# A change to a kernel

A Trainium2 kernel in Tile. Each change is traced through the code before it is run; then its result is given, and at the end why.

## The inputs

From the reference program:

~~~python
D_MODEL = 1024
BATCH = 1
SEQ = 256
DEPTH = 2
GRID_W = 64
CTX_LEN = 256
ROPE_BASE = 10000.0
CONV_K = 5
CHUNK = 64
Q_BLOCK = 128
EPS = 1e-6
N_BRANCH = 4
BRANCH_W = D_MODEL // 2
DIFF_H = 4
DIFF_HD = 64
DIFF_QK = DIFF_H * 2 * DIFF_HD
DIFF_V = DIFF_H * 2 * DIFF_HD
ML_H = 4
ML_DK = 64
ML_DV = 128
ML_QK = 2 * ML_H * ML_DK
ML_V = ML_H * ML_DV
ML_GATES = 4 * ML_H
MLA_H = 4
MLA_Q_RANK = 384
MLA_KV_RANK = 256
MLA_NOPE = 64
MLA_ROPE = 32
MLA_V = 128
SSD_H = 8
SSD_P = 64
SSD_G = 2
SSD_N = 64
D_INNER = SSD_H * SSD_P
SSD_XBC = D_INNER + 2 * SSD_G * SSD_N
SSD_DT = 2 * SSD_H
D_FF = 4 * D_MODEL
DN_ALPHA = (2 * DEPTH) ** 0.25
DN_BETA = (8 * DEPTH) ** -0.25
IN_SPLITS = (DIFF_QK, DIFF_QK, DIFF_V,
             ML_QK, ML_V, ML_V, ML_GATES,
             MLA_Q_RANK, MLA_KV_RANK, MLA_ROPE,
             D_INNER, SSD_XBC, SSD_DT)
IN_COLS = sum(IN_SPLITS)
kernel_name = 'hybrid_gated_diffusion_block'
~~~

The reference program's inputs, by name, type and shape:

~~~text
x: float32 [1, 256, 1024]
c: float32 [1, 1024]
ctx: float32 [1, 256, 1024]
c_ctx: float32 [1024]
w_mod: float32 [2, 1024, 6144]
b_mod: float32 [2, 6144]
w_in: float32 [2, 1024, 5056]
diff_lambda: float32 [2, 4, 64]
diff_subln: float32 [2, 128]
ml_conv_w: float32 [2, 5, 512]
ml_conv_b: float32 [2, 512]
ml_gate_b: float32 [2, 4, 4]
ml_norm: float32 [2, 512]
mla_q_norm: float32 [2, 384]
mla_kv_norm: float32 [2, 256]
mla_w_uq: float32 [2, 384, 384]
mla_w_ukv: float32 [2, 256, 768]
ssd_conv_w: float32 [2, 5, 768]
ssd_conv_b: float32 [2, 768]
ssd_dt_bias: float32 [2, 2, 8]
ssd_a_log: float32 [2, 2, 8]
ssd_d: float32 [2, 8]
ssd_norm: float32 [2, 512]
w_gate: float32 [2, 4, 1024, 1024]
b_gate: float32 [2, 4, 1024]
w_branch: float32 [2, 4, 512, 1024]
w_o: float32 [2, 1024, 1024]
ln1_g: float32 [2, 1024]
ln1_b: float32 [2, 1024]
w_up: float32 [2, 1024, 4096]
b_up: float32 [2, 4096]
w_down: float32 [2, 4096, 1024]
b_down: float32 [2, 1024]
ln2_g: float32 [2, 1024]
ln2_b: float32 [2, 1024]
~~~

## The kernel

This version passes the check below. Parts that the changes do not touch are left out, as marked.

~~~python
import math
from contextlib import ExitStack
import numpy as np
import concourse.bass as bass
import concourse.tile as tile
from concourse import mybir
from concourse._compat import with_exitstack
F32 = mybir.dt.float32
F32R = mybir.dt.float32r
AF = mybir.ActivationFunctionType
ALU = mybir.AluOpType
AX = mybir.AxisListType
PSUM = bass.MemoryType.PSUM
DRAM = bass.MemoryType.DRAM
P = 128
D = 1024
KT = D // P
T = 512
NT = T // P
CTX = 256
L = 2
EPS = 1e-6
ALPHA = (2 * L) ** 0.25
PRIO = 2500
C_BMOD, C_BGATE, C_BUP, C_BDOWN, C_CW, C_CB, C_SUB, C_MLN, C_QN, C_KVN, C_SSN, C_SSD = (
    0, 48, 80, 112, 120, 170, 180, 181, 185, 188, 190, 194)
NC_COLS = 198
R_GB, R_AL = 0, 32
NR = 56
FM_MLQ, FM_MLK, FM_X, FM_B, FM_C, FM_O, FM_Z, FM_Q, FM_K = 0, 2, 4, 8, 9, 10, 14, 18, 22
K_ID, K_MF, K_MB, K_DC, K_DS, K_QC, K_QS, K_E2, K_LS, K_LM, K_GM, K_SG = (
    0, 128, 256, 384, 640, 896, 1152, 1408, 1472, 1600, 1728, 1740)
NK = 1764
class Kern:
    def __init__(self, ctx, tc, ap, dbg=None):
        self.tc, self.nc, self.ap, self.dbg = tc, tc.nc, ap, dbg
        nc = tc.nc
        pool = lambda name, bufs, **kw: ctx.enter_context(tc.tile_pool(name=name, bufs=bufs, **kw))
        self.cst = pool("cst", 1)
        self.raw = pool("raw", 3)
        self.wsp = pool("wsp", 3)
        self.hp = pool("hp", 1)
        self.brp = pool("brp", 3)
        self.accp = pool("accp", 1)
        self.dtp = pool("dtp", 4)
        self.vp = pool("vp", 4)
        self.lp = pool("lp", 17)
        self.tp = pool("tp", 8)
        self.sp = pool("sp", 6)
        self.gp = pool("gp", 1)
        self.mm_ps = pool("mm_ps", 2, space=PSUM)
        self.o_ps = pool("o_ps", 1, space=PSUM)
        self.mx_ps = pool("mx_ps", 5, space=PSUM)
        self.bg, self.bg_every, self.bg_n = [], 1, 0
        self.dram = pool("dramp", 1, space=DRAM)
    def dump(self, name, ap):
        if self.dbg is not None:
            self.dbg(self.nc, name, ap)
    def big(self, dt=F32):
        return self.lp.tile([P, 512], dt, tag="L", name="L")
    def tmp(self, shape=(P, 512), dt=F32):
        return self.tp.tile(list(shape), dt, tag="T", name="T")
    def dt_(self):
        return self.dtp.tile([P, 512], F32, tag="D", name="D")
    def ops(self):
        return self.o_ps.tile([P, 512], F32, tag="O", name="O")
    def small(self, n, dt=F32, p=P):
        return self.sp.tile([p, n], dt, tag="s%d" % n, name="s%d" % n)
    def mm(self):
        return self.mm_ps.tile([P, 512], F32, tag="mm", name="mm")
    def mx(self):
        return self.mx_ps.tile([P, 512], F32, tag="mx", name="mx")
    def br(self, dt=F32R):
        return self.brp.tile([P, 4, 512], dt, tag="br", name="br")
    def soon(self):
        return self.tc.high_priority(offset=PRIO)
    def load(self, src, n):
        nc = self.nc
        self.bg_n += 1
        if self.bg and self.bg_n % self.bg_every == 0:
            self.bg.pop(0)()
        raw = self.raw.tile([P, 1024], F32, tag="raw", name="raw")
        hi = self.wsp.tile([P, 1024], F32R, tag="whi", name="whi")
        lo = self.wsp.tile([P, 1024], F32R, tag="wlo", name="wlo")
        nc.sync.dma_start(raw[:, :n], src)
        with self.soon():
            nc.scalar.activation(hi[:, :n], raw[:, :n], AF.Copy)
            nc.vector.tensor_sub(lo[:, :n], raw[:, :n], hi[:, :n].bitcast(F32))
        return hi, lo
    def split(self, src, hi, lo):
        self.nc.scalar.activation(hi, src, AF.Copy)
        self.nc.vector.tensor_sub(lo, src, hi.bitcast(F32))
    def three(self, ps, a, b, first, last):
        mm = self.nc.tensor.matmul
        mm(ps, a[0], b[0], start=first, stop=False)
        mm(ps, a[0], b[1], start=False, stop=False)
        mm(ps, a[1], b[0], start=False, stop=last)
    def fm(self, w, off, rhs, ps, first=True, last=True, m=P):
        n = len(rhs)
        for k in range(n):
            s = slice(off + k * m, off + (k + 1) * m)
            self.three(ps, (w[0][:, s], w[1][:, s]), rhs[k], first and k == 0, last and k == n - 1)
    def tm(self, src, n, kper, lhs, toks, use):
        ps = {}
        nk = len(lhs)
        def step(c):
            if c == 0:
                ps.update({t: self.mx() for t in toks})
            w = self.load(src(c), kper * n)
            for k in range(kper):
                s = slice(k * n, (k + 1) * n)
                kk = c * kper + k
                for t in toks:
                    ts_ = slice(t * P, (t + 1) * P)
                    self.three(ps[t][:, :n], (lhs[kk][0][:, ts_], lhs[kk][1][:, ts_]),
                               (w[0][:, s], w[1][:, s]), kk == 0, kk == nk - 1)
            if c == nk // kper - 1:
                for t in toks:
                    use(t, ps[t])
        return [lambda c=c: step(c) for c in range(nk // kper)]
    def tm2(self, src, kper, lhs, toks, use):
        nk = len(lhs)
        for half in range(2):
            ps = {t: self.mm() for t in toks[::2]}
            for c in range(nk // kper):
                w = self.load(src(half, c), kper * 256)
                for k in range(kper):
                    s = slice(k * 256, (k + 1) * 256)
                    kk = c * kper + k
                    for t in toks:
                        ts_ = slice(t * P, (t + 1) * P)
                        o = (t % 2) * 256
                        self.three(ps[t - t % 2][:, o:o + 256], (lhs[kk][0][:, ts_], lhs[kk][1][:, ts_]),
                                   (w[0][:, s], w[1][:, s]), kk == 0 and t % 2 == 0, kk == nk - 1 and t % 2 == 1)
            for t in toks:
                use(t, half, ps[t - t % 2][:, (t % 2) * 256:(t % 2) * 256 + 256])
    def tr(self, out, in_):
        self.nc.tensor.transpose(out, in_, self.ident[: in_.shape[0], : in_.shape[0]])
    def rsqrt(self, out, in_, eps, scale=1.0):
        nc = self.nc
        n = in_.shape[-1]
        t = self.small(n)
        nc.vector.tensor_scalar(t, in_, scale, eps, op0=ALU.mult, op1=ALU.add)
        nc.gpsimd.tensor_tensor(out, t, self.mhalf[:, 0:1].to_broadcast([P, n]), op=ALU.pow)
    def ln_sums(self, x, st, q):
        self.nc.vector.bn_stats(st[:, q, :], x[:, q * 256:(q + 1) * 256])
    def ln_stats(self, xs, toks, sums=None):
        nc = self.nc
        out = {}
        for x, t in zip(xs, toks):
# ... lines 151 to 157 left out
            nc.vector.bn_aggr(mv, st)
            rs = self.small(1)
            self.rsqrt(rs, mv[:, 1:2], EPS)
            out[t] = mv, rs
        return out
    def ln_bst(self):
        return self.sp.tile([P, 4, 6], F32, tag="bst", name="bst")
    def ln_norm(self, x, toks, stats=None):
# ... lines 166 to 168 left out
        for t in toks:
            xt = x(t)
            mv, rs = stats[t]
            nm = self.small(1)
            nc.vector.scalar_tensor_tensor(nm, mv[:, 0:1], -1.0, rs, op0=ALU.mult, op1=ALU.mult)
            xn[t] = [self.tmp(), self.tmp()]
            nc.vector.tensor_scalar(xn[t][0], xt[:, 0:512], mv[:, 0:1], rs[:, 0:1], op0=ALU.subtract, op1=ALU.mult)
            nc.scalar.activation(xn[t][1], xt[:, 512:1024], AF.Identity, bias=nm, scale=rs)
        return xn
    def ln_mod(self, xn, s, col_sc, col_sh, l, hdst, ks=range(KT), bank=None):
        nc = self.nc
        c = slice(s * CTX, (s + 1) * CTX)
        for k in ks:
            ps = (bank or self.mx)()
            for t in (2 * s, 2 * s + 1):
                self.tr(ps[:, t * P:(t + 1) * P], xn[t][k // 4][:, (k % 4) * P:(k % 4 + 1) * P])
            sc, sh = self.mod(l, col_sc + k, s), self.mod(l, col_sh + k, s)
            hi, lo = hdst[k][0][:, c], hdst[k][1][:, c]
            h32 = self.dt_()[:, c]
            if k % 2:
                nc.scalar.activation(h32, ps[:, c], AF.Identity, bias=sh, scale=sc)
                nc.scalar.activation(hi, h32, AF.Copy)
            else:
                nc.scalar.activation(hi, ps[:, c], AF.Identity, bias=sh, scale=sc)
                nc.vector.tensor_scalar(h32, ps[:, c], sc, sh, op0=ALU.mult, op1=ALU.add)
            nc.vector.tensor_sub(lo, h32, hi.bitcast(F32))
    def mod(self, l, c, s):
        return self.modt[l][:, c, s:s + 1]
    def setup(self):
        nc, ap = self.nc, self.ap
        cc = self.cst.tile([P, KT, 2], F32, name="cc")
        nc.sync.dma_start(cc, ap["cond"])
        th = self.cst.tile([P, KT, 2], F32, name="cth")
        nc.scalar.activation(th, cc, AF.Tanh, scale=0.5)
        nc.vector.scalar_tensor_tensor(th, th, 1.0, cc, op0=ALU.add, op1=ALU.mult)
        self.ct = self.cst.tile([P, KT, 32], F32, name="ct")
        nc.vector.memset(self.ct, 0.0)
        nc.vector.tensor_scalar(self.ct[:, :, 0:2], th, 0.5, None, op0=ALU.mult)
        self.mhalf = self.cst.tile([P, 1], F32, name="mhalf")
        nc.gpsimd.memset(self.mhalf, -0.5)
        self.ones = self.cst.tile([P, 2], F32, name="ones")
        nc.gpsimd.memset(self.ones, 1.0)
        self.modt = [self.cst.tile([P, 48, 2], F32, name="modt%d" % l) for l in range(L)]
        self.kc = self.cst.tile([P, NK], F32, name="kc")
# ... lines 213 to 215 left out
        self.cols = self.cst.tile([P, L, NC_COLS], F32, name="cols")
        nc.gpsimd.dma_start(self.cols, ap["cols"])
    def setup_rest(self):
# ... lines 219 to 221 left out
        self.rows = self.cst.tile([P, L, NR], F32, name="rows")
        nc.sync.dma_start(self.rows, ap["rows"].partition_broadcast(P))
        self.e2 = self.cst.tile([P, 64], F32R, name="e2")
        nc.vector.tensor_copy(self.e2, k[:, K_E2:K_E2 + 64])
        self.hb, self.abc, self.nlam, self.subc, self.mlnc, self.dh = [], [], [], [], [], []
        for l in range(L):
# ... lines 228 to 230 left out
            hb = self.cst.tile([P, 32], F32, name="hb%d" % l)
            nc.vector.tensor_scalar(hb, c[:, C_BGATE:C_BGATE + 32], 0.5, None, op0=ALU.mult)
            self.hb.append(hb)
            ab = self.cst.tile([P, 24], F32, name="ab%d" % l)
            nc.scalar.activation(ab, r[:, R_AL:R_AL + 24], AF.Exp)
            self.abc.append(ab)
            lp = self.cst.tile([P, 2, 64], F32, name="lamp%d" % l)
            lt = self.tmp()[:, 0:256]
            nc.sync.dma_start(lt, ap["lam"][l].partition_broadcast(P))
            lv = lt.rearrange("p (a b c) -> p a b c", a=2, b=2)
            nc.vector.tensor_tensor(lp, lv[:, :, 0, :], lv[:, :, 1, :], op=ALU.mult)
            ls = self.cst.tile([P, 2], F32, name="lams%d" % l)
            nc.vector.reduce_sum(ls, lp, axis=AX.X)
            nc.scalar.activation(ls, ls, AF.Exp)
            nl = self.cst.tile([P, 1], F32, name="nlam%d" % l)
            nc.vector.tensor_tensor(nl, ls[:, 1:2], ls[:, 0:1], op=ALU.subtract)
            nc.vector.tensor_scalar(nl, nl, -lam_init, None, op0=ALU.add)
            self.nlam.append(nl)
            sc = self.cst.tile([P, 1], F32, name="subc%d" % l)
            nc.vector.tensor_scalar(sc, c[:, C_SUB:C_SUB + 1], 1.0 - lam_init, None, op0=ALU.mult)
            self.subc.append(sc)
            mn = self.cst.tile([P, 4], F32, name="mlnc%d" % l)
            nc.vector.tensor_scalar(mn, c[:, C_MLN:C_MLN + 4], 0.5, None, op0=ALU.mult)
            self.mlnc.append(mn)
            dh = self.cst.tile([P, 4], F32, name="dh%d" % l)
            nc.vector.tensor_scalar(dh, c[:, C_SSD:C_SSD + 4], 0.5, None, op0=ALU.mult)
            self.dh.append(dh)
        self.xdram = self.dram.tile([T, D], F32, name="xdram")
    def mod_steps(self, l, chunks, bank, tile=None):
        nc = self.nc
        st = {}
        def step(k):
# ... lines 263 to 265 left out
            for a in range(0, len(chunks), 2):
                if tile is None:
                    raw = self.raw.tile([P, 1024], F32, tag="raw", name="raw")
# ... lines 269 to 275 left out
                nc.tensor.matmul(st["ps"][32 * j:32 * j + 32, :], self.ct[:, k, :], raws[j],
                                 start=k == 0, stop=k == KT - 1, tile_position=(0, 32 * j))
            if k == KT - 1:
                finish()
        def finish():
            n = 32 * len(chunks)
            sb = self.dt_()
            nc.scalar.activation(sb[0:n, :], st["ps"][0:n, :], AF.Copy)
            pt = self.mx()
            for b in range(4):
                self.tr(pt[:, b * P:b * P + n], sb[0:n, b * P:(b + 1) * P])
            for j, ch in enumerate(chunks):
                self.mod_finish(l, ch, pt.rearrange("p (b r) -> p b r", r=P)[:, :, 32 * j:32 * j + 2], slice(0, 2))
        return [lambda k=k: step(k) for k in range(KT)]
    def mod_slow(self, l, ch, streams):
        nc = self.nc
        acc = {}
        def step(k):
            w = self.tmp()
            nc.sync.dma_start(w, self.ap["w_mod"][l, k * P:(k + 1) * P, ch * 512:(ch + 1) * 512])
            for s in streams:
                cv = self.ct[:, k, s:s + 1]
                if k == 0:
                    acc[s] = self.tmp()
                    nc.vector.tensor_scalar(acc[s], w, cv, None, op0=ALU.mult)
                else:
                    nc.vector.scalar_tensor_tensor(acc[s], w, cv, acc[s], op0=ALU.mult, op1=ALU.add)
            if k == KT - 1:
                pt = self.mx()
                for s in streams:
                    for b in range(4):
                        o = 8 * s + 2 * b
                        nc.tensor.matmul(pt[:, o:o + 2], acc[s][:, b * P:(b + 1) * P], self.ones, start=True, stop=True)
                for s in streams:
                    self.mod_finish(l, ch, pt[:, 8 * s:8 * s + 8].rearrange("p (b r) -> p b r", r=2)[:, :, 0:1], slice(s, s + 1))
        return [lambda k=k: step(k) for k in range(KT)]
    def mod_finish(self, l, ch, src, s):
        nc = self.nc
        c0 = 4 * ch
        m = self.modt[l][:, c0:c0 + 4, s]
        nc.vector.tensor_tensor(m, src, self.cols[:, l, C_BMOD + c0:C_BMOD + c0 + 4].unsqueeze(2).to_broadcast([P, 4, s.stop - s.start]), op=ALU.add)
        if ch // 2 in (1, 4):
            nc.vector.tensor_scalar(m, m, 1.0, None, op0=ALU.add)
        elif ch // 2 == 2:
            nc.vector.tensor_scalar(m, m, 0.5, None, op0=ALU.mult)
    def win_fm(self, l, i, c0=0):
        w = self.load(self.ap["w_in_fm"][l, i], 1024)
        ps = self.mm()
        self.fm(w, 0, [(h[0][:, c0:], h[1][:, c0:]) for h in self.h], ps[:, c0:])
        return ps
    def misc(self, l):
        nc = self.nc
        self.ckv = {}
        g = self.gp.tile([P, NT, 32], F32, name="gts")
        self.gts = g
        self.krt = self.mxkr = None
        kr = self.gp.tile([P, NT, 32], F32, name="krt")
        self.krt = kr
        ckv = [self.big().rearrange("p (t e) -> p t e", t=2) for _ in range(2)]
        self.ckvt = ckv
        ss = self.small(4)
        junk = {}
        def use(t, ps):
            nc.vector.tensor_tensor(g[:, t, :], ps[:, 288:320], self.rows[:, l, R_GB:R_GB + 32], op=ALU.add)
            nc.scalar.activation(kr[:, t, :], ps[:, 256:288], AF.Copy)
            j = self.dt_()
            nc.scalar.activation(j[:, 0:256], ps[:, 0:256], AF.Square, accum_out=ss[:, t:t + 1])
            nc.scalar.activation(ckv[t // 2][:, t % 2, :], ps[:, 0:256], AF.Copy)
        def finish():
            rs = self.small(4)
            self.rsqrt(rs, ss, EPS, 1.0 / 256)
            for t in range(NT):
                nc.vector.tensor_scalar(ckv[t // 2][:, t % 2, :], ckv[t // 2][:, t % 2, :], rs[:, t:t + 1], None, op0=ALU.mult)
        return self.tm(lambda c: self.ap["w_in_ms"][l, c], 320, 2, self.h, range(NT), use) + [finish]
    def tok_major(self, l, name, toks, use):
        self.tm2(lambda half, c: self.ap[name][l, half, c], 4, self.h, toks, use)
    def gates(self, l):
        nc = self.nc
        G = self.gts
        gt = lambda nm: self.gp.tile([P, NT, 24], F32, name=nm)
        u, na, e, s, s2, q = (gt(n) for n in ("ga", "gb", "gc", "gd", "ge", "gf"))
        sg = self.kc[:, K_SG:K_SG + 24].unsqueeze(1).to_broadcast([P, NT, 24])
        nc.vector.tensor_tensor(u, G[:, :, 0:24], sg, op=ALU.mult)
        nc.vector.scalar_tensor_tensor(na, u, -1.0, u, op0=ALU.mult, op1=ALU.min)
        nc.scalar.activation(e, na, AF.Exp)
        nc.vector.tensor_scalar(s, e, 2.0, None, op0=ALU.add)
        nc.vector.reciprocal(s, s)
        nc.vector.tensor_tensor(s, s, e, op=ALU.mult)
        nc.vector.tensor_tensor(s2, s, s, op=ALU.mult)
        nc.vector.tensor_scalar(q, s2, 1.0 / 15, None, op0=ALU.mult)
        for c in (13, 11, 9, 7, 5, 3):
            nc.vector.scalar_tensor_tensor(q, q, 1.0 / c, s2, op0=ALU.add, op1=ALU.mult)
        nc.vector.scalar_tensor_tensor(q, q, 1.0, s, op0=ALU.add, op1=ALU.mult)
        nc.vector.tensor_scalar(u, u, 0.0, None, op0=ALU.max)
        nc.vector.scalar_tensor_tensor(u, q, 2.0, u, op0=ALU.mult, op1=ALU.add)
        sp_ = u
        AL = self.tmp().rearrange("p (t c) -> p t c", t=NT)
        nc.vector.memset(AL, 0.0)
        ab = self.abc[l].unsqueeze(1).to_broadcast([P, NT, 24])
        nc.vector.scalar_tensor_tensor(q, sp_, -1.0, ab, op0=ALU.mult, op1=ALU.mult)
        for d in range(2):
            nc.vector.tensor_copy(AL[:, :, 32 * d:32 * d + 12], q[:, :, 12 * d:12 * d + 12])
            nc.vector.tensor_copy(AL[:, :, 64 + 32 * d + 8:64 + 32 * d + 12], G[:, :, 24 + 4 * d:28 + 4 * d])
        ps = self.ops()
        for t in range(NT):
            self.tr(ps[:, t * P:(t + 1) * P], AL[:, t, :])
        rt = lambda: self.tmp((64, 512))
        AR, IR, CI, SF, M = rt(), rt(), rt(), rt(), rt()
        nc.scalar.activation(AR, ps[0:64, :], AF.Copy)
        nc.scalar.activation(IR, ps[64:128, :], AF.Copy)
        F, B = slice(0, 32), slice(32, 64)
        scan = nc.vector.tensor_tensor_scan
        AS = rt()
        for b in range(NT):
            s0, s1 = b * P, (b + 1) * P - 1
            back = slice(s1, s0 - 1 if b else None, -1)
            cum = lambda o, i: scan(out=o, data0=i, data1=i, initial=0.0, op0=ALU.add, op1=ALU.min)
            cum(CI[F, s0:s1 + 1], AR[F, s0:s1 + 1])
            cum(CI[B, back], AR[B, back])
        scan(out=M[F, :], data0=AR[F, :], data1=IR[F, :], initial=0.0, op0=ALU.add, op1=ALU.max)
        scan(out=M[B, 255::-1], data0=AR[B, 255::-1], data1=IR[B, 255::-1], initial=0.0, op0=ALU.add, op1=ALU.max)
        scan(out=M[B, 511:255:-1], data0=AR[B, 511:255:-1], data1=IR[B, 511:255:-1], initial=M[B, 0:1], op0=ALU.add, op1=ALU.max)
        blk = lambda a: a.rearrange("p (b t) -> p b t", t=P)
        sm = lambda nm: self.gp.tile([64, 4], F32, name=nm)
        ME, TO, MP, DC = sm("gME"), sm("gTO"), sm("gMP"), sm("gDC")
        for dst, src in ((ME, M), (TO, CI)):
# ... lines 402 to 408 left out
        nc.vector.tensor_tensor(DC, TO, MP, op=ALU.add)
        nc.vector.tensor_tensor(DC, DC, ME, op=ALU.subtract)
        nc.scalar.activation(DC, DC, AF.Exp)
        bc4 = lambda a: a.unsqueeze(2).to_broadcast([64, 4, P])
        T1, T2 = self.big(), self.big()
        nc.vector.tensor_tensor(T1[0:64, :], CI, IR, op=ALU.subtract)
        nc.vector.tensor_tensor(blk(SF), bc4(TO), blk(CI), op=ALU.subtract)
        nc.vector.tensor_tensor(SF, SF, IR, op=ALU.add)
        nc.vector.tensor_tensor(blk(T1)[64:128], blk(SF), bc4(ME), op=ALU.subtract)
        nc.vector.tensor_tensor(blk(T2)[0:64], blk(CI), bc4(MP), op=ALU.add)
        nc.vector.tensor_tensor(T2[0:64, :], T2[0:64, :], M, op=ALU.subtract)
        nc.vector.tensor_scalar(T2[64:128, :], M, -1.0, None, op0=ALU.mult)
        nc.vector.tensor_tensor(AS, CI, M, op=ALU.subtract)
        rhl = self.gp.tile([P, 512], F32R, name="rhl")
        nc.vector.tensor_copy(rhl[0:64, :], AS)
        nc.vector.tensor_tensor(rhl[64:128, :], AS, rhl[0:64, :].bitcast(F32), op=ALU.subtract)
        self.rhl = rhl
        cl = lambda nm: self.gp.tile([P, NT, 64], F32, name=nm)
        C1, WS, IA, EM = cl("C1"), cl("WS"), cl("IA"), cl("EM")
        for src, a, b, fa in ((T1, C1, WS, AF.Copy), (T2, IA, EM, AF.Exp)):
            ps = self.ops()
            for t in range(NT):
                self.tr(ps[:, t * P:(t + 1) * P], src[:, t * P:(t + 1) * P])
            nc.scalar.activation(a, blk(ps)[:, :, 0:64], fa)
            nc.scalar.activation(b, blk(ps)[:, :, 64:128], AF.Exp)
# ... lines 434 to 442 left out
        Dx = self.gp.tile([64, 12, 4], F32, name="Dx")
        nc.vector.tensor_tensor(Dx, self.kc[0:64, K_GM:K_GM + 12].unsqueeze(2).to_broadcast([64, 12, 4]),
                                DC.unsqueeze(1).to_broadcast([64, 12, 4]), op=ALU.mult)
        ps = self.ops()
        nc.tensor.matmul(ps[:, 0:32], self.kc[0:64, K_LS:K_LS + P], Dx[:, 0:8, :], start=True, stop=True)
        nc.tensor.matmul(ps[:, 32:48], self.kc[0:64, K_LM:K_LM + P], Dx[:, 8:12, :], start=True, stop=True)
        dec = self.gp.tile([P, 48], F32, name="dec")
# ... lines 450 to 452 left out
    ORDER = ((0, 1, 2, 3), (1, 0, 3, 2))
    def conv(self, l, i, ps, c0, silu_out):
        nc = self.nc
        raw = self.dt_()
# ... lines 457 to 461 left out
        a3 = acc[:, c0:].rearrange("p (s t) -> p s t", s=ns)
        nc.scalar.activation(acc[:, c0:], ps[:, c0:], AF.Identity, bias=self.cols[:, l, C_CB + i:C_CB + i + 1], scale=cw(2))
        for j in (0, 1, 3, 4):
            o = j - 2
            a, b = max(0, -o), CTX - max(0, o)
            nc.vector.scalar_tensor_tensor(a3[:, :, a:b], r3[:, :, a + o:b + o], cw(j), a3[:, :, a:b],
                                           op0=ALU.mult, op1=ALU.add)
        nc.scalar.activation(raw[:, c0:], acc[:, c0:], AF.Tanh, scale=0.5)
        nc.vector.scalar_tensor_tensor(silu_out[:, c0:], raw[:, c0:], 1.0, acc[:, c0:], op0=ALU.add, op1=ALU.mult)
    def decay_rows(self, row, js):
        nc = self.nc
        ps = self.mx()
        a, b = js[0] * P, (js[-1] + 1) * P
        nc.tensor.matmul(ps[:, a:b], self.e2[:, row:row + 1].to_broadcast([P, P]), self.rhl[:, a:b], start=True, stop=True)
        E = self.tmp()
        for j in js:
            nc.scalar.activation(E[:, j * P:(j + 1) * P], ps[:, j * P:(j + 1) * P], AF.Relu, bias=self.C1[:, j, row:row + 1], scale=-1.0)
        nc.scalar.activation(E[:, a:b], E[:, a:b], AF.Exp, scale=-1.0)
        return E
    def masked(self, S, js, scale, dst):
        n = len(js)
        v = lambda x: x[:, js[0] * P:(js[-1] + 1) * P].rearrange("p (b t) -> p b t", t=P)
        for d in range(2):
            self.nc.vector.scalar_tensor_tensor(v(dst[d]), v(S), scale, self.mask[d].unsqueeze(1).to_broadcast([P, n, P]),
                                                op0=ALU.mult, op1=ALU.mult)
    def mlstm_in(self, l, js, which):
        if which[0] == 0:
            self.qk = []
        for i in which:
            c0 = 0 if (i >= 2 or js[0] == 0) else CTX
            ps = self.win_fm(l, FM_MLQ + i, c0)
            o = self.big()
            self.conv(l, i, ps, c0, o)
            self.qk.append(o)
    def mlstm_v(self, l, js):
        nc = self.nc
        self.mv = {}
        def use(t, half, ps):
            if half == 0:
                self.mv[t] = self.vp.tile([P, 4, 129], F32, tag="v", name="v")
                nc.vector.memset(self.mv[t][:, :, 128:129], 1.0)
            nc.scalar.activation(self.mv[t][:, 2 * half:2 * half + 2, 0:128], ps.rearrange("p (h e) -> p h e", h=2), AF.Copy)
        self.tok_major(l, "w_in_mv", range(NT), use)
    def mlstm(self, l, js):
        nc = self.nc
        qk, v1 = self.qk, self.mv
        kt = []
        for half in range(2):
            ps = self.mx()
            for b in range(2):
                t = 2 * half + b
                for m in range(2):
                    self.tr(ps[:, b * 256 + m * P:b * 256 + (m + 1) * P], qk[2 + m][:, t * P:(t + 1) * P])
            o = self.big()
            nc.scalar.activation(o, ps, AF.Copy)
            kt.append(o)
        state = [dict(), dict()]
        for d in range(2):
            prev = None
            for b in self.ORDER[d][:3]:
                kw = self.tmp()
                nc.vector.tensor_tensor(kw[:, 0:256].rearrange("p (h e) -> p h e", h=4),
                                        kt[b // 2][:, (b % 2) * 256:(b % 2) * 256 + 256].rearrange("p (h e) -> p h e", h=4),
# ... lines 525 to 530 left out
                st = self.sp.tile([P, 2, 129], F32, tag="st", name="st")
# ... lines 532 to 538 left out
        before = [{self.ORDER[d][i]: state[d][self.ORDER[d][i - 1]] for i in range(1, 4)} for d in range(2)]
        H = {j: self.big() for j in js}
        for h in range(4):
            r0, m = 64 * (h % 2), h // 2
            S = self.mx()
# ... lines 544 to 546 left out
            W = [self.tmp(), self.tmp()]
            self.masked(S, js, 1.0 / 32, W)
            a, b_ = js[0] * P, (js[-1] + 1) * P
            for d in range(2):
                E = self.decay_rows(32 * d + 8 + h, js)
                nc.vector.tensor_tensor(W[d][:, a:b_], E[:, a:b_], W[d][:, a:b_], op=ALU.mult)
            for j in js:
                c = slice(j * P, (j + 1) * P)
                X = self.mx()[:, 0:258].rearrange("p (a e) -> p a e", a=2)
                Y = self.mx()[:, 0:258].rearrange("p (a e) -> p a e", a=2)
                t = self.tmp()[:, 0:258].rearrange("p (a e) -> p a e", a=2)
                for d in range(2):
                    nc.tensor.matmul(X[:, d, :], W[d][:, c], v1[j][:, h, :], start=True, stop=True)
                    if j in before[d]:
                        nc.tensor.matmul(Y[:, d, :], qk[m][r0:r0 + 64, c], before[d][j][r0:r0 + 64, m, :], start=True, stop=True)
                        nc.scalar.activation(t[:, d, :], Y[:, d, :], AF.Copy, scale=self.IA[:, j, 32 * d + 8 + h:32 * d + 9 + h])
                        nc.vector.tensor_tensor(t[:, d, :], t[:, d, :], X[:, d, :], op=ALU.add)
                    else:
# ... lines 565 to 575 left out
    def mlstm_o(self, l, js):
        nc = self.nc
        c0 = js[0] * P
        self.so = so = []
        for i in range(4):
            ps = self.win_fm(l, FM_O + i, c0)
            o = self.big()
            nc.scalar.activation(o[:, c0:], ps[:, c0:], AF.Tanh, scale=0.5)
            nc.vector.tensor_scalar(o[:, c0:], o[:, c0:], 1.0, None, op0=ALU.add)
            so.append(o)
    def mlstm_out(self, l, js):
# ... lines 587 to 590 left out
        for j0 in js[::2]:
            pair = (j0, j0 + 1)
            rs, hn, pt = {}, {}, {}
            for j in pair:
                ss, rs[j] = self.small(4), self.small(4)
                hn[j] = self.tmp()
                for h in range(4):
                    nc.scalar.activation(hn[j][:, 0:P], self.mH[j][:, h * P:(h + 1) * P], AF.Square, accum_out=ss[:, h:h + 1])
# ... lines 599 to 612 left out
    def ssd_in(self, l, js):
        self.xbc = []
        for i in range(6):
            c0 = 0 if (i < 5 or js[0] == 0) else CTX
            ps = self.win_fm(l, FM_X + i, c0)
            o = self.big()
            self.conv(l, 4 + i, ps, c0, o)
            self.xbc.append(o)
    def ssd(self, l, js):
# ... lines 622 to 625 left out
        ps = self.mx()
# ... lines 627 to 631 left out
        for g in range(2):
            r = slice(64 * g, 64 * g + 64)
            S = self.mx()
# ... lines 635 to 638 left out
            self.masked(S, js, 0.125, Sm[g])
        v = lambda x: x.rearrange("p (b h e) -> p b h e", b=NT, h=2)
        self.sY = []
        for m in range(4):
            g = m // 2
            r = slice(64 * g, 64 * g + 64)
            ps = self.mx()
            for t in range(NT):
                self.tr(ps[:, t * P:(t + 1) * P], xT[m][:, t * P:(t + 1) * P])
            xt = self.tmp()
            nc.scalar.activation(xt, ps, AF.Copy)
            bc = lambda col, i, n: col[:, i, :].unsqueeze(3).to_broadcast([P, n, 2, 64])
            yi = self.tmp()
            seen = set()
            for d in range(2):
                xw = self.tmp()
                nc.vector.tensor_tensor(v(xw), v(xt), self.WS[:, :, 32 * d + 2 * m:32 * d + 2 * m + 2].unsqueeze(3).to_broadcast([P, NT, 2, 64]),
                                        op=ALU.mult)
                od = self.ORDER[d]
# ... lines 658 to 662 left out
                st = self.sp.tile([P, 3, P], F32, tag="sst", name="sst", bufs=2)
# ... lines 664 to 677 left out
                for grp, add in ((new, False), (old, True)):
# ... lines 679 to 681 left out
                    assert grp == list(range(g0, g1))
                    o = self.tmp() if add else yi
                    nc.vector.tensor_tensor(v(o)[:, g0:g1], v(ps)[:, g0:g1],
                                            self.IA[:, g0:g1, 32 * d + 2 * m:32 * d + 2 * m + 2].unsqueeze(3).to_broadcast([P, g1 - g0, 2, 64]),
# ... lines 686 to 690 left out
            for d in range(2):
                x_ = self.tmp()
                nc.vector.tensor_tensor(v(x_)[:, js[0]:], v(xt)[:, js[0]:],
                                        self.dt[:, js[0]:, 12 * d + 2 * m:12 * d + 2 * m + 2].unsqueeze(3).to_broadcast([P, nj, 2, 64]), op=ALU.mult)
                xd.append(x_)
                for hh in range(2):
                    E = self.decay_rows(32 * d + 2 * m + hh, js)
# ... lines 698 to 710 left out
    def ssd_z(self, l, js):
        nc = self.nc
        c0 = js[0] * P
        Y = self.sY
        for m in range(4):
            ps = self.win_fm(l, FM_Z + m, c0)
            th = self.dt_()
            nc.scalar.activation(th[:, c0:], ps[:, c0:], AF.Tanh, scale=0.5)
            nc.vector.scalar_tensor_tensor(th[:, c0:], th[:, c0:], 1.0, ps[:, c0:], op0=ALU.add, op1=ALU.mult)
            nc.vector.tensor_tensor(Y[m][:, c0:], Y[m][:, c0:], th[:, c0:], op=ALU.mult)
    def ssd_out(self, l, js):
        nc = self.nc
        Y = self.sY
# ... lines 724 to 726 left out
        for j0 in js[::2]:
            pair = (j0, j0 + 1)
            rs, yn, pt = {}, {}, {}
            for j in pair:
                c = slice(j * P, (j + 1) * P)
                pt[j] = self.mx()
                for m in range(4):
                    self.tr(pt[j][:, m * P:(m + 1) * P], Y[m][:, c])
                ss, rs[j] = self.small(2), self.small(2)
                yn[j] = self.tmp()
                for g in range(2):
                    nc.scalar.activation(yn[j][:, 0:256], pt[j][:, 256 * g:256 * g + 256], AF.Square, accum_out=ss[:, g:g + 1])
                self.rsqrt(rs[j], ss, 4 * EPS, 1.0 / 256)
            for j in pair:
                nc.vector.tensor_tensor(v2(yn[j]), v2(pt[j]), rs[j].unsqueeze(2).to_broadcast([P, 2, 256]), op=ALU.mult)
            for j in pair:
                pt[j] = self.mx()
                for m in range(4):
                    self.tr(pt[j][:, m * P:(m + 1) * P], yn[j][:, m * P:(m + 1) * P])
            for j in pair:
                c = slice(j * P, (j + 1) * P)
# ... lines 748 to 750 left out
    def rope(self, src, dst, cos, sin, half, p=P):
        nc = self.nc
        rot = self.dt_()[:p, 0:256]
        perm = [i ^ half for i in range(32)]
        nc.vector.stream_shuffle(rot, src, perm)
        nc.vector.tensor_tensor(rot, rot, sin[:p], op=ALU.mult)
        nc.vector.tensor_tensor(src, src, cos[:p], op=ALU.mult)
        for o, r in dst:
            nc.vector.tensor_tensor(o, src[r], rot[r], op=ALU.add)
    def diff_k(self, l, js):
        nc = self.nc
        cos, sin = self.kc[:, K_DC:K_DC + 256], self.kc[:, K_DS:K_DS + 256]
        self.dk = []
        for i in range(4):
            ps = self.win_fm(l, FM_K + i)
            o = self.big()
            nc.scalar.activation(o[:, 0:CTX], ps[:, 0:CTX], AF.Copy)
            r = self.dt_()[:, 0:256]
            nc.scalar.activation(r, ps[:, CTX:], AF.Copy)
            self.rope(r, [(o[:, CTX:], slice(0, P))], cos, sin, 16)
            self.dk.append(o)
    def diff_q(self, l, js):
# ... lines 773 to 776 left out
        for i in range(4):
            ps = self.win_fm(l, FM_Q + i, c0)
            o = self.big()
            if c0 == 0:
                nc.scalar.activation(o[:, 0:CTX], ps[:, 0:CTX], AF.Copy, scale=0.125)
            r = self.dt_()[:, 0:256]
            nc.scalar.activation(r, ps[:, CTX:], AF.Copy, scale=0.125)
            self.rope(r, [(o[:, CTX:], slice(0, P))], cos, sin, 16)
            self.dq.append(o)
    def diff_v(self, l, js):
        self.dv = self.values(lambda half, c: self.ap["w_in_v"][l, half, c], 4, self.h)
    def values(self, src, kper, lhs):
        out = {}
        def use(t, half, ps):
            if half == 0:
                out[t] = self.vp.tile([P, 4, 129], F32, tag="v", name="v").rearrange("p a b -> p (a b)")[:, 0:512]
            self.nc.scalar.activation(out[t][:, 256 * half:256 * half + 256], ps, AF.Copy)
        self.tm2(src, kper, lhs, range(NT), use)
        return out
    def softmax(self, q, k, nk, ssum):
        nc = self.nc
        S = self.mx()
        nc.tensor.matmul(S[:, 0:nk], q, k, start=True, stop=True)
        nm = self.small(1)
        nc.vector.reduce_max(nm, S[:, 0:nk], axis=AX.X, negate=True)
        Pm = self.tmp()
        nc.scalar.activation(Pm[:, 0:nk], S[:, 0:nk], AF.Exp, bias=nm, accum_out=ssum)
        return Pm
    def attend(self, Pm, nk, v, out, h):
        nc = self.nc
        pt = self.mx()
        nb = nk // P
        for b in range(nb):
            self.tr(pt[:, b * P:(b + 1) * P], Pm[:, b * P:(b + 1) * P])
        aT = self.big()
        nc.scalar.activation(aT[:, 0:nk], pt[:, 0:nk], AF.Copy)
        for b in range(nb):
            nc.tensor.matmul(out, aT[:, b * P:(b + 1) * P], v[b][:, h * P:(h + 1) * P], start=b == 0, stop=b == nb - 1)
    def diff(self, l, js):
        nc = self.nc
        v4 = lambda x: x.rearrange("p (h e) -> p h e", h=4)
        for j in js:
            c = slice(j * P, (j + 1) * P)
            nk = CTX if j < 2 else T
            O = self.ops()
            for h in range(4):
# ... lines 823 to 831 left out
                self.attend(Ps[0], nk, self.dv, O[:, h * P:(h + 1) * P], h)
            ss, rs, o = self.small(4), self.small(4), self.big()
            for h in range(4):
                nc.scalar.activation(o[:, 0:P], O[:, h * P:(h + 1) * P], AF.Square, accum_out=ss[:, h:h + 1])
            self.rsqrt(rs, ss, EPS, 1.0 / 128)
            nc.vector.tensor_tensor(v4(o), v4(O), rs.unsqueeze(2).to_broadcast([P, 4, P]), op=ALU.mult)
            self.dn[j] = o
    def diff_out(self, l, s):
        nc = self.nc
        b = self.br().rearrange("p a (b e) -> p a b e", b=2).rearrange("p a b e -> p (a b) e")
        hi, lo = b[:, 0:4, :], b[:, 4:8, :]
        v4 = lambda x: x.rearrange("p (h e) -> p h e", h=4)
        for i in range(2):
            c = slice(i * P, (i + 1) * P)
            o = self.dn[2 * s + i]
            ps = self.mx()
            for h in range(4):
                self.tr(ps[:, h * P:(h + 1) * P], o[:, h * P:(h + 1) * P])
            nc.scalar.activation(hi[:, :, c], v4(ps), AF.Copy, scale=self.subc[l])
            nc.vector.scalar_tensor_tensor(lo[:, :, c], v4(ps), self.subc[l], hi[:, :, c].bitcast(F32), op0=ALU.mult, op1=ALU.subtract)
        return hi, lo
    def mla_cq(self, l, js):
        nc = self.nc
        qT = [self.accp.tile([P, 512], F32R, tag="acc%d" % m, name="qT") for m in range(6)]
        qn = [(qT[2 * m], qT[2 * m + 1]) for m in range(3)]
        def use(t, ps):
            ss, rs, jk = self.small(1), self.small(1), self.dt_()
            nc.scalar.activation(jk[:, 0:384], ps[:, 0:384], AF.Square, accum_out=ss)
            self.rsqrt(rs, ss, EPS, 1.0 / 384)
            nc.scalar.activation(jk[:, 0:384], ps[:, 0:384], AF.Copy, scale=rs)
            pt = self.mx()
            for m in range(3):
                self.tr(pt[:, m * P:(m + 1) * P], jk[:, m * P:(m + 1) * P])
            for m in range(3):
                col = self.cols[:, l, C_QN + m:C_QN + m + 1]
                cs = slice(t * P, (t + 1) * P)
                nc.scalar.activation(qn[m][0][:, cs], pt[:, m * P:(m + 1) * P], AF.Copy, scale=col)
                nc.vector.scalar_tensor_tensor(qn[m][1][:, cs], pt[:, m * P:(m + 1) * P], col, qn[m][0][:, cs].bitcast(F32),
                                               op0=ALU.mult, op1=ALU.subtract)
        for f in self.tm(lambda c: self.ap["w_in_cq"][l, c], 384, 2, self.h, js, use):
            f()
        self.qn = qn
    def mla_in(self, l, js):
        nc = self.nc
        c0 = js[0] * P
        qn = self.qn
        kvn = []
        for m in range(2):
            ps = self.mx()
            for t in range(NT):
                self.tr(ps[:, t * P:(t + 1) * P], self.ckvt[t // 2][:, t % 2, m * P:(m + 1) * P])
            hi, lo = self.big(F32R), self.big(F32R)
            col = self.cols[:, l, C_KVN + m:C_KVN + m + 1]
            nc.scalar.activation(hi, ps, AF.Copy, scale=col)
            nc.vector.scalar_tensor_tensor(lo, ps, col, hi.bitcast(F32), op0=ALU.mult, op1=ALU.subtract)
            kvn.append((hi, lo))
        cos, sin = self.kc[:, K_QC:K_QC + 256], self.kc[:, K_QS:K_QS + 256]
        sc = 96 ** -0.5
        self.ck = [self.big() for _ in range(4)]
        ps = self.mx()
        for t in range(NT):
            self.tr(ps[0:32, t * P:(t + 1) * P], self.krt[:, t, :])
        krs = self.dt_()
        nc.scalar.activation(krs[0:32, :], ps[0:32, :], AF.Copy)
        self.rope(krs[0:32, CTX:], [(krs[0:32, CTX:], slice(0, 32))], cos, sin, 8, p=32)
        for h in range(4):
            nc.vector.tensor_copy(self.ck[h][64:96, :], krs[0:32, :])
        w = self.load(self.ap["w_uk"][l], 512)
        for m in range(2):
            ps = self.mm()
            self.fm(w, 256 * m, kvn, ps)
            for hh in range(2):
                nc.scalar.activation(self.ck[2 * m + hh][0:64, :], ps[64 * hh:64 * hh + 64, :], AF.Copy)
        self.cv = self.values(lambda half, c: self.ap["w_uv"][l, half], 2, kvn)
        self.cq = [self.big() for _ in range(4)]
        for m in range(3):
            w = self.load(self.ap["w_uq"][l, m], 384)
            ps = self.mm()
            self.fm(w, 0, [(a[:, c0:], b[:, c0:]) for a, b in qn], ps[:, c0:])
            if m < 2:
                for hh in range(2):
                    nc.scalar.activation(self.cq[2 * m + hh][0:64, c0:], ps[64 * hh:64 * hh + 64, c0:], AF.Copy, scale=sc)
            else:
                t = self.dt_()
                nc.scalar.activation(t[:, c0:], ps[:, c0:], AF.Copy, scale=sc)
                self.rope(t[:, CTX:], [(t[:, CTX:], slice(0, P))], cos, sin, 8)
                for h in range(4):
                    nc.vector.tensor_copy(self.cq[h][64:96, c0:], t[32 * h:32 * h + 32, c0:])
    def mla(self, l, js):
        nc = self.nc
        bh, bl = self.br(), self.br()
        v4 = lambda x: x.rearrange("p (h e) -> p h e", h=4)
        for j in js:
            c = slice(j * P, (j + 1) * P)
            nk = CTX if j < 2 else T
            O = self.ops()
            sm = self.small(4)
            for h in range(4):
                Pm = self.softmax(self.cq[h][0:96, c], self.ck[h][0:96, 0:nk], nk, sm[:, h:h + 1])
                self.attend(Pm, nk, self.cv, O[:, h * P:(h + 1) * P], h)
            nc.vector.reciprocal(sm, sm)
            o = self.tmp()
            nc.vector.tensor_tensor(v4(o), v4(O), sm.unsqueeze(2).to_broadcast([P, 4, P]), op=ALU.mult)
            ps = self.mx()
            for h in range(4):
                self.tr(ps[:, h * P:(h + 1) * P], o[:, h * P:(h + 1) * P])
            self.split(v4(ps), bh[:, :, c], bl[:, :, c])
        return bh, bl
    def merge(self, l, i, br, c, first=False, last=False, part=range(4)):
# ... lines 941 to 945 left out
        for m2 in part:
            for mm in range(2):
# ... lines 948 to 953 left out
                t = self.dt_()
                with self.soon():
                    nc.scalar.activation(t[:, c], pg[:, c], AF.Tanh, scale=0.5, bias=self.hb[l][:, 8 * i + m:8 * i + m + 1])
                pb = self.mx() if last else self.mm()
                self.fm(wb, 512 * mm, rb, pb[:, c])
                with self.soon():
                    if first:
                        nc.vector.scalar_tensor_tensor(self.acc[m][:, c], t[:, c], 1.0, pb[:, c], op0=ALU.add, op1=ALU.mult)
# ... lines 962 to 964 left out
                if last:
                    if len(self.mg) < KT:
                        self.mg.append((self.big(F32R), self.big(F32R)))
                    hi, lo = self.mg[m]
                    self.split(self.acc[m][:, c], hi[:, c], lo[:, c])
    def residual(self, yT, x, toks):
        nc = self.nc
        st = {t: self.ln_bst() for t in toks}
        nxt = yT(0)
        for q in range(4):
            ps = self.mx()
            for mm in range(2):
# ... lines 977 to 979 left out
                for i, t in enumerate(toks):
                    self.tr(ps[:, i * 256 + mm * P:i * 256 + (mm + 1) * P], y[:, t * P:(t + 1) * P])
            for i, t in enumerate(toks):
                xs = x(t)[:, q * 256:(q + 1) * 256]
# ... lines 984 to 986 left out
    def ln_params(self, l, i):
        g = []
        for a in range(2):
            for b in range(2):
                t = self.vp.tile([P, 4, 129], F32, tag="v", name="v").rearrange("p a b -> p (a b)")[:, 0:512]
                self.nc.sync.dma_start(t, self.ap["ln"][l, i, a, b * 512:(b + 1) * 512].partition_broadcast(P))
                g.append(t)
        return g
    def ln_affine(self, x, stats, g):
        nc = self.nc
        mv, rs = stats
        sm = self.small(2)
        for i in range(2):
            xi = x[:, i * 512:(i + 1) * 512]
            nc.vector.scalar_tensor_tensor(xi, xi, mv[:, 0:1], g[i], op0=ALU.subtract, op1=ALU.mult)
            nc.vector.scalar_tensor_tensor(xi, xi, rs[:, 0:1], g[2 + i], op0=ALU.mult, op1=ALU.add, accum_out=sm[:, i:i + 1])
        return sm
    def ln_again(self, x, sm):
        nc = self.nc
        mu, nm, rs = self.small(1), self.small(1), self.small(1)
        nc.vector.tensor_scalar(mu, sm[:, 0:1], sm[:, 1:2], 1.0 / D, op0=ALU.add, op1=ALU.mult)
        nc.vector.tensor_scalar(nm, mu, -1.0, None, op0=ALU.mult)
        ss = self.small(2)
        for i in range(2):
            j = self.tmp()
            nc.scalar.activation(j, x[:, i * 512:(i + 1) * 512], AF.Square, bias=nm, accum_out=ss[:, i:i + 1])
        nc.vector.tensor_tensor(rs, ss[:, 0:1], ss[:, 1:2], op=ALU.add)
        r = self.small(1)
        self.rsqrt(r, rs, EPS, 1.0 / D)
        return mu, r
    def alloc_h(self):
        return [(self.hp.tile([P, 512], F32R, tag="h", name="h", bufs=16), self.hp.tile([P, 512], F32R, tag="h", name="h", bufs=16))
                for _ in range(KT)]
    def load_x(self, l, streams, eng):
        out = {}
        for s in streams:
            x = self.brp.tile([P, 2, D], F32, tag="br", name="x")
            if l == 0:
                src = self.ap["ctx"] if s == 0 else self.ap["x"]
            else:
                src = self.xdram[s * CTX:(s + 1) * CTX, :]
            eng.dma_start(x, src.rearrange("(t p) d -> p t d", p=P))
            out[s] = x
        return lambda t: out[t // 2][:, t % 2, :]
    def mixers(self, l, js, late):
# ... lines 1032 to 1053 left out
        self.acc = [self.accp.tile([P, 512], F32, tag="acc%d" % m, name="acc") for m in range(KT)]
# ... lines 1055 to 1077 left out
        self.merge(l, 3, bD, c)
    def scaled(self, l, src, col, s):
        y = self.dt_()
        c = slice(s * CTX, (s + 1) * CTX)
        with self.soon():
            self.nc.scalar.activation(y[:, c], src[:, c], AF.Copy, scale=self.mod(l, col, s))
        return y
    def wo(self, l, m, s):
        c = slice(s * CTX, (s + 1) * CTX)
        w = self.load(self.ap["w_o"][l, m], 1024)
        ps = self.mm()
        self.fm(w, 0, [(a[:, c], b[:, c]) for a, b in self.mg], ps[:, c])
        return self.scaled(l, ps, 16 + m, s)
    def up(self, l, ch, m, us, c):
# ... lines 1092 to 1094 left out
        ps = self.mm()
        self.fm(w, 0, [(h[0][:, c], h[1][:, c]) for h in self.h], ps[:, c])
        u = self.dt_()
        if len(us) <= m:
            us.append((self.big(F32R), self.big(F32R)))
        hi, lo = us[m]
        with self.soon():
            nc.scalar.activation(u[:, c], ps[:, c], AF.Relu, bias=self.cols[:, l, C_BUP + mu:C_BUP + mu + 1])
            nc.scalar.activation(hi[:, c], u[:, c], AF.Square)
            nc.vector.tensor_tensor(u[:, c], u[:, c], u[:, c], op=ALU.mult)
            nc.vector.tensor_sub(lo[:, c], u[:, c], hi[:, c].bitcast(F32))
    def down(self, l, ch, m, us, c):
        nc = self.nc
        w = self.load(self.ap["w_down"][l, ch, m], 1024)
        ps = self.mm()
        self.fm(w, 0, [(a[:, c], b[:, c]) for a, b in us], ps[:, c])
        acc = self.acc[m]
        with self.soon():
            if ch == 0:
                nc.scalar.activation(acc[:, c], ps[:, c], AF.Identity, bias=self.cols[:, l, C_BDOWN + m:C_BDOWN + m + 1])
            else:
                nc.vector.tensor_tensor(acc[:, c], acc[:, c], ps[:, c], op=ALU.add)
        return acc
# ... lines 1118 to 1127 left out
        def out_proj(s):
            sums = self.residual(lambda m: self.wo(l, m, s), x, toks(s))
            st = self.ln_stats([x(t) for t in toks(s)], toks(s), sums)
            return {t: self.ln_again(x(t), self.ln_affine(x(t), st[t], g1)) for t in toks(s)}
        def modulated(s, l, col_sc, col_sh, h, st):
            self.ln_mod(self.ln_norm(x, toks(s), st), s, col_sc, col_sh, l, h)
# ... lines 1134 to 1211 left out
def _fm(w, m=P):
    s = w.shape[:-2]
    K, M = w.shape[-2:]
    w = w.reshape(s + (K // P, P, M // m, m))
    n = len(s)
    w = w.transpose(tuple(range(n)) + (n + 2, n + 1, n, n + 3))
    return np.ascontiguousarray(w).reshape(s + (M // m, P, K // P * m))
def _tm(w, kper):
    s = w.shape[:-2]
    K, N = w.shape[-2:]
    w = w.reshape(s + (K // P // kper, kper, P, N))
    n = len(s)
    w = w.transpose(tuple(range(n)) + (n, n + 2, n + 1, n + 3))
    return np.ascontiguousarray(w).reshape(s + (K // P // kper, P, kper * N))
def _tm2(w, kper):
    return np.stack([_tm(w[..., 0:256], kper), _tm(w[..., 256:512], kper)], 1)
def _rope_tables(d, pos, reps):
    half = d // 4
    inv = (np.float32(10000.0) ** (-np.arange(half, dtype=np.float32) * np.float32(2.0) / np.float32(2 * half))).astype(np.float32)
    row = np.repeat(np.arange(4, dtype=np.float32), 64)
    col = np.tile(np.arange(64, dtype=np.float32), 4)
    c, s = [], []
    for p in (row, col):
        ang = (p[:, None] * inv[None, :]).astype(np.float32)
        c += [np.cos(ang).T, np.cos(ang).T]
        s += [-np.sin(ang).T, np.sin(ang).T]
    return np.tile(np.concatenate(c), (reps, 1)), np.tile(np.concatenate(s), (reps, 1))
def _consts():
# ... lines 1240 to 1255 left out
    k[:, K_SG:K_SG + 24] = np.tile(np.concatenate([np.ones(8), -np.ones(4)]), 2)[None, :]
# ... lines 1257 to 1265 left out
    gt, dt = w[..., 3072:3088], w[..., 5040:5056]
# ... lines 1267 to 1282 left out
    col = lambda v: v.reshape(L, -1, P).transpose(2, 0, 1)
# ... lines 1284 to 1288 left out
    gb, db, al = g["ml_gate_b"], g["ssd_dt_bias"], g["ssd_a_log"]
# ... lines 1290 to 1295 left out
def kernel(**inputs):
    import concourse.bacc as bacc
    from concourse.bass_utils import run_bass_kernel_spmd
    nc = bacc.Bacc("TRN2", target_bir_lowering=False, num_devices=1)
    arrays = arrays_of(inputs)
    ap = {n: nc.dram_tensor(n, v.shape, mybir.dt.from_np(v.dtype), kind="ExternalInput").ap() for n, v in arrays.items()}
    ap["out"] = nc.dram_tensor("out", (256, D), F32, kind="ExternalOutput").ap()
    with tile.TileContext(nc) as tc:
        program(tc, ap)
    r = run_bass_kernel_spmd(nc, [arrays], core_ids=[0])
    return r.results[0]["out"].reshape(1, 256, D)
~~~

## The check

Each version is built for the chip and then run in the instruction-level simulator with its race detector on. The run must end, and the outputs must be finite and agree with the reference within bounds. A version can fail by a data race, a semaphore race, a deadlock, NaN or inf, wrong values, a read of memory that it has not written, or a refusal by the build. The simulator fills memory that was never written with NaN and refuses most reads of bytes that still belong to an earlier tile. Tile gives a tile its slot at its first write; tiles of one tag take their slots in the order in which the code first writes them, while other ready work may be reordered; a deadlock over slots is found when the kernel is built.

## Change 1, to the kernel above

~~~diff
--- before.py
+++ after.py
@@ -44,8 +44,8 @@
         self.accp = pool("accp", 1)
         self.dtp = pool("dtp", 4)
         self.vp = pool("vp", 4)
-        self.lp = pool("lp", 17)
-        self.tp = pool("tp", 8)
+        self.lp = pool("lp", 15)
+        self.tp = pool("tp", 10)
         self.sp = pool("sp", 6)
         self.gp = pool("gp", 1)
         self.mm_ps = pool("mm_ps", 2, space=PSUM)
@@ -343,8 +343,9 @@
             nc.scalar.activation(ckv[t // 2][:, t % 2, :], ps[:, 0:256], AF.Copy)
         def finish():
             rs = self.small(4)
-            self.rsqrt(rs, ss, EPS, 1.0 / 256)
-            for t in range(NT):
+            with self.soon():
+              self.rsqrt(rs, ss, EPS, 1.0 / 256)
+              for t in range(NT):
                 nc.vector.tensor_scalar(ckv[t // 2][:, t % 2, :], ckv[t // 2][:, t % 2, :], rs[:, t:t + 1], None, op0=ALU.mult)
         return self.tm(lambda c: self.ap["w_in_ms"][l, c], 320, 2, self.h, range(NT), use) + [finish]
     def tok_major(self, l, name, toks, use):
@@ -878,12 +879,14 @@
         kvn = []
         for m in range(2):
             ps = self.mx()
-            for t in range(NT):
+            with self.soon():
+              for t in range(NT):
                 self.tr(ps[:, t * P:(t + 1) * P], self.ckvt[t // 2][:, t % 2, m * P:(m + 1) * P])
             hi, lo = self.big(F32R), self.big(F32R)
             col = self.cols[:, l, C_KVN + m:C_KVN + m + 1]
-            nc.scalar.activation(hi, ps, AF.Copy, scale=col)
-            nc.vector.scalar_tensor_tensor(lo, ps, col, hi.bitcast(F32), op0=ALU.mult, op1=ALU.subtract)
+            with self.soon():
+                nc.scalar.activation(hi, ps, AF.Copy, scale=col)
+                nc.vector.scalar_tensor_tensor(lo, ps, col, hi.bitcast(F32), op0=ALU.mult, op1=ALU.subtract)
             kvn.append((hi, lo))
         cos, sin = self.kc[:, K_QC:K_QC + 256], self.kc[:, K_QS:K_QS + 256]
         sc = 96 ** -0.5
~~~

### Trace

**Step 1. The diff, hunk by hunk.**
- Hunk 1: `lp` goes from 17 to 15 bufs (tag "L", [P, 512], 2048 bytes per partition per slot), and `tp` from 8 to 10 (tag "T", largest shape [P, 512], also 2048 bytes).
- Hunk 2: in `misc.finish`, the `rsqrt` and the four in-place scalings of `ckv` go under `self.soon()`. Buffers: `ss`, `rs`, two "L" tiles.
- Hunk 3a: in `mla_in`, the four transposes into `ps` (tag "mx") go under `soon()`.
- Hunk 3b: in `mla_in`, the writes of `hi` and `lo` (tag "L") go under `soon()`; the `big` calls stay outside it.

**Step 2. Space after hunk 1.**
`big` makes `[P, 512]` of F32 or F32R, so a slot is 512 × 4 = 2048 bytes. `tmp` defaults to the same size, and its smaller shapes `(64, 512)` have the same free size. The pools move by −4096 and +4096 bytes, a net of 0. Space is unchanged, and no shape or dtype alters.

**Step 3. Hunk 2, order of data.**
Question: can the scaling run before `use` has filled `ckv` and `ss`? The producers are `accum_out=ss[:, t:t + 1]` and `nc.scalar.activation(ckv[t // 2][:, t % 2, :], ps[:, 0:256], AF.Copy)`. They are traced before `finish`, which is the last element of the list returned by `misc`. Priority alters only the choice among ready instructions; read-after-write edges remain. `rsqrt` reads all four columns of `ss`, so it depends on t = 0, 1, 2 and 3. Each scaling reads `rs[:, t:t + 1]`, written by the `gpsimd` pow, and Tile puts that wait in. The loop keeps its body: the header is indented two spaces past the `with`, and the body further still. Those dependencies close this question.

**Step 4. Hunk 3a.**
The transposes read `self.ckvt[t // 2][:, t % 2, m * P:(m + 1) * P]` for t = 0 to 3: tile 0 twice, then tile 1 twice. Their writer is `finish`. The output columns of `ps` are 0–127, 128–255, 256–383 and 384–511, exactly one 2 KiB bank. `ps` is first written by the t = 0 transpose, in the same code order among "mx" tiles as before. The PSUM page of the Trainium skill warns of two engines on one bank and quadrant; here the ScalarE and VectorE reads depend on all four transposes, and Tile serializes same-bank pairs of engines. No new access is added.

**Step 5. Hunk 3b.**
`hi` is written by ScalarE from `ps`, and `lo` by VectorE from `ps` and `hi.bitcast(F32)`, so the edge from `hi` to `lo` is traced. A raised priority could invite these "L" first writes ahead of older ones, but tiles of one tag are first written in code order. Operands and dtypes are as before: one PSUM tensor input, with `col` a pointer scalar in SBUF. Nothing wrong arises from this hunk's own lines.

**Step 6. Who holds "L" slots: the mixer parts.**
With 15 slots, the large holders are counted.
- `mla_in`: `ckvt` 2, `kvn` 2 × 2 = 4, `ck` 4, `cq` 4. That is 14 if none is released, and `ckvt` is released after the m = 1 transposes.
- `diff`: `dk` 4, `dq` 4, `dn` up to 4 and one `aT`, plus `ckvt` 2 if it is still unread. That is 4 + 4 + 3 + 2 + 1 = 14 during the last j.

The exact order sits in `mixers`, whose lines are partly left out, so no verdict is drawn from these sums. Holders in later phases remain to be counted.

**Step 7. Who holds "L" slots: the merged result.**
In `merge`, under `last`:
`if len(self.mg) < KT: self.mg.append((self.big(F32R), self.big(F32R)))`, then `hi, lo = self.mg[m]` and `self.split(self.acc[m][:, c], hi[:, c], lo[:, c])`.

KT = D // P = 8. Each m adds two "L" tiles:
- m = 0: tiles 1 and 2.
- m = 3: tiles 7 and 8.
- m = 6: tiles 13 and 14.
- m = 7: tile 15 (`hi`) and tile 16 (`lo`).

Question: are fewer than eight pairs ever enough? The reader is `wo`: `w = self.load(self.ap["w_o"][l, m], 1024)` and `self.fm(w, 0, [(a[:, c], b[:, c]) for a, b in self.mg], ps[:, c])`. `fm` sets `n = len(rhs)` and steps through the weight in slices of m = 128. A load of 1024 columns is 8 slices, one per pair, and D = 1024 is the contraction length. All eight pairs, 16 tiles, are therefore needed.

**Step 8. Could an early slot be freed in time?**
`wo` is called for every m as `residual(lambda m: self.wo(l, m, s), ...)`, and every call reads all of `self.mg`. `mg[0]` keeps a reader until the last `wo` of the last stream. Inside a single `wo`, k = 0 reads `mg[0]` and k = 7 reads both halves of `mg[7]`: `three` issues `mm(ps, a[0], b[1], ...)` with b[1] = `lo`. The next `wo` reads `mg[0]` again.

With 17 slots, 16 fit and one is spare. With 15, even if every other "L" tile is free, tiles 1–15 take all the slots. The first write of tile 16, `lo` of m = 7, needs a slot. The 15 holders are released only after all `wo` calls, and those need tile 16. That is a cycle, and priorities cannot break it because it is made of data and slot waits.

**Step 9. The feed-forward holder, for completeness.**
`up` does `us.append((self.big(F32R), self.big(F32R)))` when `len(us) <= m`. `down` loads 1024 columns of `w_down` and walks `for a, b in us`, which again gives 8 slices, 8 pairs and 16 tiles. The same shortage recurs there, although the loop over chunks is in left-out lines.

**Step 10. The two extra "T" slots.**
No line lets `mg` or `us` use tag "T": both call `self.big`, which draws only from `self.lp`. The added `tp` slots therefore relieve nothing.

**Step 11. Weighing.**
The priority changes in hunks 2 and 3 keep their dependencies and look harmless. Reducing "L" to 15 slots against 16 tiles that must be live together is certain on every schedule. It is met no later than the first layer's `wo`. The forecast is that the builder finds a slot deadlock: the split into `mg[7]` waits on `wo`, and `wo` waits on that split. Space is neutral, so a refusal for lack of room is not expected.

Verdict before the run: it deadlocks (chance of passing: 2 in 100).

### Result

The version deadlocked.

~~~text
DeadlockException: Deadlock detected!
Tile v_10205 (needed by I-10206, InstDMACopy from kernel.py::995) is waiting for a slot of tag 'v' (without tag= or offset=, a tile's tag is its name) of pool 'vp' (bufs=4); all of that tag's slots are held by v_5857, v_5859, v_5861, v_5863.
Tile whi_6447 (needed by I-6450, InstActivation from kernel.py::87) is waiting for a slot of tag 'whi' (without tag= or offset=, a tile's tag is its name) of pool 'wsp' (bufs=3); all of that tag's slots are held by whi_6338, whi_6372, whi_6407.
Tile raw_6556 (needed by I-6559, InstDMACopy from kernel.py::85) is waiting for a slot of tag 'raw' (without tag= or offset=, a tile's tag is its name) of pool 'raw' (bufs=3); all of that tag's slots are held by raw_6446, raw_6481, raw_6521.
Tile L_6332 (needed by I-6334, InstTensorTensor from kernel.py::92) is waiting for a slot of tag 'L' (without tag= or offset=, a tile's tag is its name) of pool 'lp' (bufs=15); all of that tag's slots are held by L_5949, L_5950, L_6001, L_6002, L_6059, L_6060, L_6111, L_6112, L_6169, L_6170, L_6221, L_6222, L_6279, L_6280, L_6331.
Tile mm_6412 (needed by I-6413, InstMatmult from kernel.py::95) is waiting for a slot of tag 'mm' (without tag= or offset=, a tile's tag is its name) of pool 'mm_ps' (bufs=2); all of that tag's slots are held by mm_6343, mm_6377.
If the tiles on a line above must be live at the same time, raise bufs= for their tag or give some of them another tag.
  line 1306, in kernel: with tile.TileContext(nc) as tc:
~~~

## Why change 1 failed

Another version passed the same check. Against the failing version:

~~~diff
--- before.py
+++ after.py
@@ -44,8 +44,8 @@
         self.accp = pool("accp", 1)
         self.dtp = pool("dtp", 4)
         self.vp = pool("vp", 4)
-        self.lp = pool("lp", 15)
-        self.tp = pool("tp", 10)
+        self.lp = pool("lp", 17)
+        self.tp = pool("tp", 8)
         self.sp = pool("sp", 6)
         self.gp = pool("gp", 1)
         self.mm_ps = pool("mm_ps", 2, space=PSUM)
@@ -344,17 +344,18 @@
         def finish():
             rs = self.small(4)
             with self.soon():
-              self.rsqrt(rs, ss, EPS, 1.0 / 256)
-              for t in range(NT):
-                nc.vector.tensor_scalar(ckv[t // 2][:, t % 2, :], ckv[t // 2][:, t % 2, :], rs[:, t:t + 1], None, op0=ALU.mult)
+                self.rsqrt(rs, ss, EPS, 1.0 / 256)
+                for t in range(NT):
+                    nc.vector.tensor_scalar(ckv[t // 2][:, t % 2, :], ckv[t // 2][:, t % 2, :], rs[:, t:t + 1], None, op0=ALU.mult)
         return self.tm(lambda c: self.ap["w_in_ms"][l, c], 320, 2, self.h, range(NT), use) + [finish]
     def tok_major(self, l, name, toks, use):
         self.tm2(lambda half, c: self.ap[name][l, half, c], 4, self.h, toks, use)
     def gates(self, l):
         nc = self.nc
         G = self.gts
-        gt = lambda nm: self.gp.tile([P, NT, 24], F32, name=nm)
-        u, na, e, s, s2, q = (gt(n) for n in ("ga", "gb", "gc", "gd", "ge", "gf"))
+        u = self.gp.tile([P, NT, 24], F32, name="ga")
+        w = self.tmp()
+        na, e, s, s2, q = (w[:, 96 * i:96 * i + 96].rearrange("p (t c) -> p t c", t=NT) for i in range(5))
         sg = self.kc[:, K_SG:K_SG + 24].unsqueeze(1).to_broadcast([P, NT, 24])
         nc.vector.tensor_tensor(u, G[:, :, 0:24], sg, op=ALU.mult)
         nc.vector.scalar_tensor_tensor(na, u, -1.0, u, op0=ALU.mult, op1=ALU.min)
@@ -880,8 +881,8 @@
         for m in range(2):
             ps = self.mx()
             with self.soon():
-              for t in range(NT):
-                self.tr(ps[:, t * P:(t + 1) * P], self.ckvt[t // 2][:, t % 2, m * P:(m + 1) * P])
+                for t in range(NT):
+                    self.tr(ps[:, t * P:(t + 1) * P], self.ckvt[t // 2][:, t % 2, m * P:(m + 1) * P])
             hi, lo = self.big(F32R), self.big(F32R)
             col = self.cols[:, l, C_KVN + m:C_KVN + m + 1]
             with self.soon():
~~~

The message has `L_6332`, needed by an InstTensorTensor at `kernel.py::92`, waiting on tag 'L' with bufs=15, and it lists 15 holders: `L_5949`/`L_5950` and six more adjacent pairs, plus `L_6331`.

That matches `merge`, where each m runs `self.mg.append((self.big(F32R), self.big(F32R)))`. Seven pairs make 14 tiles, and the eighth `hi` is the 15th. The waiting instruction is the `tensor_sub(lo, ...)` in `split`, which would write the eighth `lo`, tile 16: the message puts the `activation` that writes `whi` in `load` at line 87, and line 92, five lines further on in the printed code, is that `tensor_sub`.

`wo` reads `for a, b in self.mg` in every call, so all 8 × 2 = 16 tiles must be live together. The first 15 keep a reader in `wo`, and `wo` waits for the sixteenth. The waits on `whi`, `raw`, `mm` and `v` are likely work stalled behind this one.

The deciding rule is Tile's: tiles of one tag share its `bufs` slots (the pool's `bufs` unless the tile call gives its own), and a slot is freed only after all accesses to its tile. Hunk 1 of the repair restores `pool("lp", 17)`, which holds 16 with one spare, and that cures the shortage.

On a chip. The build stops while the instructions are being ordered, so no program exists and nothing reaches a chip.

The trace in hindsight. Steps 7 and 8 decided it: 16 tiles that must be live together against 15 slots. The holders in the message fit, with 14 tiles in seven adjacent pairs, then `L_6331`, and `L_6332` waiting. 

Step 6 was rightly left without a verdict, since the order in `mixers` and lines of `diff` are left out. The result does not show its exact sums, only that the "L" tiles written before `mg` in the first layer got through with 15 slots. Step 9, the same shortage in `up` and `down`, is not run in this version, because the build stops earlier; its chunk loop is left out. The passing version has 17 slots there, against the 16 that the printed lines ask for.

To carry over. When a change lowers the bufs of a shared tag, count the tiles of that tag that one consumer reads together, here the list `mg` filled by `self.big` and read whole by each `wo`, and compare with the new count; slots added to another tag do not help.
